# A change to a kernel

A Trainium2 kernel in raw Bass. Each change is traced through the code before it is run; then its result is given, and at the end why.

## The inputs

From the reference program:

~~~python
D_MODEL = 1024
BATCH = 1
SEQ = 512
DEPTH = 1
DEC_BATCH = 1
DEC_SEQ = 1024
PAST_LEN = 128
HEAD_DIM = 64
HQ_A = 8
HKV_A = 2
H_B = 8
D_MIX = (HQ_A + H_B) * HEAD_DIM
SPLITS = (HQ_A * HEAD_DIM,
          HQ_A * HEAD_DIM + HKV_A * HEAD_DIM,
          HQ_A * HEAD_DIM + 2 * HKV_A * HEAD_DIM,
          HQ_A * HEAD_DIM + 2 * HKV_A * HEAD_DIM + H_B * HEAD_DIM,
          HQ_A * HEAD_DIM + 2 * HKV_A * HEAD_DIM + 2 * H_B * HEAD_DIM)
D_IN = HQ_A * HEAD_DIM + 2 * HKV_A * HEAD_DIM + 3 * H_B * HEAD_DIM
WINDOW = 128
BLK = 128
ROPE_THETA = 500000.0
ROT_DIM = HEAD_DIM // 4
GRID_W = 64
NA_ROWS = 8
NA_COLS = 16
NA_QROWS = 2
N_COLBLK = GRID_W // NA_COLS
KEY_COLS = 2 * NA_COLS
N_EXPERTS = 16
CAP_FACTOR = 2
D_EXPERT = 2 * D_MODEL
RMS_EPS = 1e-6
NEG_INF = -1e30
kernel_name = "hymba_window_natten_ec_moe_encoder"
_drawn_inputs = setup_inputs
def setup_inputs(seed: int = 0) -> dict:
    key = jax.random.key(seed)
    ks = jax.random.split(key, 16)
    f32 = jnp.float32
    nrm = lambda k, shape, s: jax.random.normal(k, shape, f32) * s
    return {
        "x_prompt": nrm(ks[0], (BATCH, SEQ, D_MODEL), 1.0),
        "x_sample": nrm(ks[1], (DEC_BATCH, DEC_SEQ, D_MODEL), 1.0),
        "g_attn": 1.0 + nrm(ks[2], (DEPTH, D_MODEL), 0.01),
        "w_in": nrm(ks[3], (DEPTH, D_MODEL, D_IN), D_MODEL ** -0.5),
        "g_out_a": 1.0 + nrm(ks[4], (DEPTH, HQ_A * HEAD_DIM), 0.01),
        "g_out_b": 1.0 + nrm(ks[5], (DEPTH, H_B * HEAD_DIM), 0.01),
        "sink_a": nrm(ks[6], (DEPTH, HQ_A), 0.5),
        "rpb_b": nrm(ks[7], (DEPTH, H_B, 2 * NA_ROWS - 1, 2 * NA_COLS - 1), 0.1),
        "w_out": nrm(ks[8], (DEPTH, D_MIX, D_MODEL), D_MIX ** -0.5),
        "g_ffn": 1.0 + nrm(ks[9], (DEPTH, D_MODEL), 0.01),
        "w_router": nrm(ks[10], (DEPTH, D_MODEL, N_EXPERTS), D_MODEL ** -0.5),
        "w_gate": nrm(ks[11], (DEPTH, N_EXPERTS, D_MODEL, D_EXPERT), D_MODEL ** -0.5),
        "w_up": nrm(ks[12], (DEPTH, N_EXPERTS, D_MODEL, D_EXPERT), D_MODEL ** -0.5),
        "w_down": nrm(ks[13], (DEPTH, N_EXPERTS, D_EXPERT, D_MODEL), D_EXPERT ** -0.5),
        "g_final": 1.0 + nrm(ks[14], (D_MODEL,), 0.01),
    }
def setup_inputs(seed=0):
    import zlib
    import numpy as np
    out = dict(_drawn_inputs(seed))
    spreads = {}
    factors = {'g_attn': 3.62,
     'g_out_a': 7.271,
     'g_out_b': 17.638,
     'sink_a': 64.0,
     'g_ffn': 6.211,
     'g_final': 32.886}
    for name, (base, spread) in spreads.items():
        noise = np.random.default_rng([zlib.crc32(name.encode()), seed]).standard_normal(out[name].shape)
        drawn = base * np.exp(spread * noise) if base else spread * noise
        out[name] = __import__('jax').numpy.asarray(drawn.astype(out[name].dtype))
    for name, factor in factors.items():
        out[name] = (out[name] * factor).astype(out[name].dtype)
    return out
~~~

## The kernel

This version passes the check below. Parts that the changes do not touch are left out, as marked.

~~~python
import numpy as np
from contextlib import ExitStack
import concourse.bass as bass
from concourse import mybir
F32 = mybir.dt.float32
F32R = mybir.dt.float32r
BF16 = mybir.dt.bfloat16
U32 = mybir.dt.uint32
ACT = mybir.ActivationFunctionType
ALU = mybir.AluOpType
AX = mybir.AxisListType
P = 128
D = 1024
DT = D // P
S_TOK, P_TOK = 1024, 512
# ... lines 16 to 20 left out
GROUPS = TOK // GROUP
HD = 64
# ... lines 23 to 27 left out
ROTATED = QA + KA
CHUNKS = QA + KA + QB + KB + V_CHUNKS
# ... lines 30 to 32 left out
SCALE = float(HD) ** -0.5
NEG = -1e30
EXPERTS = 16
DF = 2048
FT = DF // P
S_CAP, P_CAP = 2 * S_TOK // EXPERTS, 2 * P_TOK // EXPERTS
# ... lines 39 to 47 left out
class Values:
    def __init__(self, sample, prompt):
        self.sample, self.prompt = sample, prompt
    def tiles(self, first, n):
        if first < S_TILES:
            return self.sample[:, first:first + n, :]
        return self.prompt[:, first - S_TILES:first - S_TILES + n, :]
# ... lines 55 to 61 left out
def buffers(nc, ctx):
    def sb(name, shape, dt=F32):
        return ctx.enter_context(nc.sbuf_tensor(name, shape, dt))
    def ps(name, shape, dt=F32):
        return ctx.enter_context(nc.psum_tensor(name, shape, dt))
    def sem(name):
        return ctx.enter_context(nc.semaphore(name))
    return sb, ps, sem
def three_pass(nc, out, stationary, moving, first, last):
# ... lines 71 to 73 left out
    return nc.tensor.matmul(out, sl, mh, start=False, stop=last)
# ... lines 75 to 90 left out
def project(nc, d, keep):
    ctx = ExitStack()
    with ctx:
        sb, ps, sem = buffers(nc, ctx)
# ... lines 95 to 104 left out
        ident = sb("pj_ident", [P, P])
        x0_hi = sb("pj_x0_hi", [P, DT, GROUP], F32R)
        x0_lo = sb("pj_x0_lo", [P, DT, GROUP], F32R)
        x_hi, x_lo = [x0_hi, keep.x1_hi, x0_hi], [x0_lo, keep.x1_lo, x0_lo]
# ... lines 109 to 115 left out
        turn_ps = [ps(f"pj_turn{i}", [P, 512]) for i in range(4)]
        out_ps = [ps(f"pj_out{i}", [P, 512]) for i in range(2)]
        v_ps = ps("pj_v", [P, 512])
# ... lines 119 to 140 left out
        N = GROUPS * CHUNKS
# ... lines 142 to 147 left out
        def _(sp):
# ... lines 149 to 163 left out
            sp.dma_start(ident[:], d["ident"]).then_inc(const_in, 16)
# ... lines 165 to 171 left out
            for i in range(N):
                g, n = divmod(i, CHUNKS)
                if i + W_SLOTS < N:
# ... lines 175 to 183 left out
        def _(act):
            def split(i):
# ... lines 186 to 188 left out
                act.activation(w_hi[:, i % W_SLOTS, :, :].rearrange("p j c -> p (j c)"),
                               w[:, i % W_SLOTS, :], ACT.Copy).then_inc(hi_w, 1)
# ... lines 191 to 199 left out
            def high(t):
                g, c = t // G_TILES, t % G_TILES * P
                for h in range(2):
                    act.wait_ge(transposed, 2 * t + h + 1)
                    act.activation(x_hi[g][:, 4 * h:4 * h + 4, c:c + P],
                                   turn_ps[2 * (t % 2) + h][:].rearrange("p (j c) -> p j c", j=4),
                                   ACT.Copy).then_inc(hi_x, 1)
# ... lines 207 to 216 left out
            for i in range(N + 1):
                if 0 < i:
                    act.wait_ge(chunk_done, i)
                    g, q = divmod(i - 1, CHUNKS)
                    src, t0 = out_ps[(i - 1) % 2][:], g * GROUP
                    if q < ROTATED or q == FIRST_V:
                        slot = (q if q < ROTATED else ROTATED) % 2
# ... lines 224 to 227 left out
                        act.activation(raw[:, slot, :], src, ACT.Copy,
                                       scale=SCALE if q < QA else 1.0).then_inc(taken, 1)
                    elif q < ROTATED + QB:
                        dst = keep.q.at(slice(0, P), QA + q - ROTATED, t0, GROUP)
                        act.activation(dst.rearrange("p (s r c) -> p r s c", s=STRIPS, r=Q_ROWS),
                                       src.rearrange("p (r s c) -> p r s c", s=STRIPS, r=Q_ROWS),
                                       ACT.Copy, scale=SCALE).then_inc(taken, 1)
                    elif q < FIRST_V:
                        act.activation(keep.k.at(slice(0, P), KA + q - ROTATED - QB, t0, GROUP), src,
                                       ACT.Copy).then_inc(taken, 1)
                    else:
                        act.activation(keep.vt.at(slice(0, P), q - FIRST_V - 1, t0, GROUP), src,
                                       ACT.Copy).then_inc(taken, 1)
                if i + AHEAD < N:
# ... lines 242 to 247 left out
        def _(dve):
# ... lines 249 to 280 left out
            for i in range(N + 2):
                if i + AHEAD < N:
                    split(i + AHEAD)
                g, q = divmod(i - 1, CHUNKS)
                if i > 0 and q < ROTATED and g < GROUPS:
# ... lines 286 to 295 left out
                    dst = (keep.q.at(slice(0, P), q, g * GROUP, GROUP) if q < QA
                           else keep.k.at(slice(0, P), 0, g * GROUP, GROUP))
# ... lines 298 to 300 left out
                if q == FIRST_V and g < GROUPS:
                    dve.wait_ge(v_turned, g + 1)
                    dve.tensor_copy(keep.v.tiles(g * G_TILES, G_TILES), v_ps[:].rearrange("p (t c) -> p t c", t=G_TILES)).then_inc(v_copied, 1)
                if next_tile(i, 1) is not None:
                    norm(next_tile(i, 1))
                if next_tile(i, 3) is not None:
                    low(next_tile(i, 3))
        @block.tensor
        def _(pe):
            def turn(t):
                pe.wait_ge(normed, t + 1)
                for h in range(2):
                    if t >= 2:
                        pe.wait_ge(lo_x, 2 * (t - 2) + h + 1)
                    for j in range(4):
                        c0 = (4 * h + j) * P
                        last = nc.tensor.transpose(turn_ps[2 * (t % 2) + h][:, j * P:(j + 1) * P],
                                                   xn[:, c0:c0 + P], ident[:])
                    last.then_inc(transposed, 1)
            pe.wait_ge(const_in, 32)
            for t in range(G_TILES):
                turn(t)
            for i in range(N + 1):
                g, n = divmod(i, CHUNKS)
                if i < N:
                    pe.wait_ge(lo_w, i + 1)
                    if i >= 2:
                        pe.wait_ge(taken, i - 1)
                    if n == 0:
                        pe.wait_ge(lo_x, (g + 1) * (2 * G_TILES))
                    s = i % W_SLOTS
                    for j in range(DT):
                        last = three_pass(nc, out_ps[i % 2][:], (w_hi[:, s, j, :], w_lo[:, s, j, :]),
                                          (x_hi[g][:, j, :], x_lo[g][:, j, :]), j == 0, j == DT - 1)
                    last.then_inc(chunk_done, 1)
                g, q = divmod(i - 1, CHUNKS)
                if q == FIRST_V:
                    pe.wait_ge(taken, i)
                    if g:
                        pe.wait_ge(v_copied, g)
                    for t in range(G_TILES):
                        c = slice(t * P, (t + 1) * P)
                        last = nc.tensor.transpose(v_ps[:, c], raw[:, ROTATED % 2, c], ident[:])
                    last.then_inc(v_turned, 1)
                if next_tile(i, 2) is not None:
                    turn(next_tile(i, 2))
WINDOW_KEYS = 3 * P
PAIRS = 4
STRIPS, Q_ROWS, Q_COLS, K_COLS = 4, 8, 16, 32
KEY_COL = [0, 8, 24, 32]
BIAS_STRIPS = [0, 1, 3]
NEAR_KEYS = 12 * K_COLS
V_ROWS = P // K_COLS
NEAR_ROWS = [(0, 0, 12), (8, 4, 12), (0, 0, 8)]
GRID_H = [16, 16, 8]
V_TILES = [(0, V_ROWS * i) for i in range(4)] + [(S_TOK, V_ROWS * i) for i in range(2)]
class Window:
    def __init__(self, tile, first_key, keys, mask_at):
        self.window = True
        self.tile, self.first_key, self.keys, self.mask_at = tile, first_key, keys, mask_at
class Near:
    def __init__(self, number, kind, strip):
        self.window = False
        self.number, self.kind, self.strip = number, kind, strip
        self.group = 0 if kind < 2 else S_TOK
        self.q_row, self.k_row, rows = NEAR_ROWS[kind]
        self.keys = rows * K_COLS
        self.v_tiles = [V_TILES.index((self.group, self.k_row + V_ROWS * i)) for i in range(self.keys // P)]
def attention_blocks():
    window = []
    for first, tiles in ((0, S_TILES), (S_TILES, TILES - S_TILES)):
        for b in range(tiles):
            lo, hi = max(b - 1, 0), min(b + 1, tiles - 1)
            window.append(Window(first + b, first + lo, (hi - lo + 1) * P, (lo - b + 1) * P))
    near = [Near(3 * strip + kind, kind, strip) for strip in range(STRIPS) for kind in range(3)]
    lead = 2
    turns = [b for pair in zip(window[lead:], near) for b in pair]
    return window[:lead] + turns + near[len(window) - lead:]
def attend(nc, d, keep):
    ctx = ExitStack()
    with ctx:
        sb, ps, sem = buffers(nc, ctx)
        blocks = attention_blocks()
        units = [(b, pair, bi) for bi, b in enumerate(blocks) for pair in range(PAIRS)]
# ... lines 385 to 391 stand in the diff
            v_step[near_start[3 * (strip - 1) + i // 2] + 1 + 2 * (i % 2) if strip else n] = n
        bias = sb("at_bias", [P, BIASES, 2 * PAIRS, NEAR_KEYS])
        band = sb("at_band", [P, WINDOW_KEYS])
        sink = sb("at_sink", [P, 2 * PAIRS])
        neg_sink = sb("at_neg_sink", [P, 2 * PAIRS])
        ident = sb("at_ident", [P, P])
        v_stage = sb("at_v_stage", [P, 2, PAIRS, P])
        v_near = sb("at_v_near", [P, V_SLOTS, PAIRS * P])
# ... lines 400 to 410 stand in the diff
        negated = sem("at_negated")
        scored = sem("at_scored")
        added = sem("at_added")
        bounded = sem("at_bounded")
        sink_at = sem("at_sink_at")
        exped = sem("at_exped")
        sink_exped = sem("at_sink_exped")
        summed = sem("at_summed")
        inverted = sem("at_inverted")
        flipped_ps = sem("at_flipped_ps")
        copied = [sem("at_copied_act"), sem("at_copied_dve")]
        v_staged = sem("at_v_staged")
# ... lines 423 to 428 stand in the diff
        @block.sync
        def _(sp):
            def load_bias(n):
                b = blocks[near_start[n] // PAIRS]
                slot, strip = n % BIASES, BIAS_STRIPS.index(1 if b.strip == 2 else b.strip)
                sp.dma_start(bias[:, slot, :, 0:b.keys],
                             d["near_bias"][b.kind, strip][:, :, 0:b.keys]).then_inc(bias_in[slot], 16)
            sp.dma_start(ident[:], d["ident"]).then_inc(const_in, 16)
            sp.dma_start(band[:], d["band"]).then_inc(const_in, 16)
            sp.dma_start(sink[:], d["sink"]).then_inc(const_in, 16)
            for n in range(BIASES):
                load_bias(n)
            for bi, b in enumerate(blocks):
                sp.wait_ge(scaled, PAIRS * (bi + 1))
                if b.window:
                    sp.dma_start(d["o"][b.tile][:, 0:512], o[:, bi % 2, :]).then_inc(stored[bi % 2], 16)
                else:
                    rows = d["o_grid"][(b.group // GRID_W) + b.q_row:(b.group // GRID_W) + b.q_row + Q_ROWS,
                                       b.strip * Q_COLS:(b.strip + 1) * Q_COLS, 512:1024]
                    sp.dma_start(rows, o[:, bi % 2, :]).then_inc(stored[bi % 2], 16)
                    if b.number + BIASES < len(near_start):
                        load_bias(b.number + BIASES)
            for i in range(2):
                sp.wait_ge(stored[i], 16 * len(blocks) // 2)
        @block.gpsimd
        def _(pool):
            def stage_v(n):
                strip, i = divmod(n, len(V_TILES))
                t0 = V_TILES[i][0] + V_TILES[i][1] * GRID_W
                if n >= 2:
                    pool.wait_ge(v_turned, n - 1)
                for c in range(PAIRS):
                    src = keep.vt.at(slice(0, P), c, t0, V_ROWS * GRID_W).rearrange("p (r c) -> p r c", c=GRID_W)
                    pool.tensor_copy(v_stage[:, n % 2, c, :].rearrange("p (r c) -> p r c", c=K_COLS),
                                     src[:, :, KEY_COL[strip]:KEY_COL[strip] + K_COLS]).then_inc(v_staged, 1)
            step_of = {n: u for u, n in v_step.items()}
            for u in range(N):
                for n in step_of:
                    if u == (step_of[n - 2] + 1 if n >= 2 else 0):
                        stage_v(n)
        def v_slots_free(eng, n):
            if n >= V_SLOTS:
                last_block = 3 * (n // len(V_TILES) - 1) - 1
# ... lines 472 to 478 stand in the diff
                    for h in range(2):
                        p = probs[:, (2 * u + h) % PROBS, 0:b.keys]
                        act.activation(p, p, ACT.Exp, bias=neg_top[:, r, h:h + 1],
                                       accum_out=sums[:, r, h:h + 1]).then_inc(exped, 1)
# ... lines 483 to 489 stand in the diff
                    if 2 * v >= FLIPS:
                        act.wait_ge(weighed, v - FLIPS // 2 + 1)
                    act.activation(flipped[:, 2 * v % FLIPS, 0:keys], flip_ps[0][:, 0:keys],
                                   ACT.Copy).then_inc(copied[0], 1)
                if u in v_step:
                    n = v_step[u]
                    act.wait_ge(v_turned, n + 1)
                    v_slots_free(act, n)
                    act.activation(v_near[:, n % V_SLOTS, :], v_ps[n % 2][:], ACT.Copy).then_inc(v_copied, 1)
        @block.vector
        def _(dve):
# ... lines 501 to 507 stand in the diff
                    if not b.window and pair == 0:
                        dve.wait_ge(bias_in[b.number % BIASES], 16 * (b.number // BIASES + 1))
                    for h in range(2):
                        dve.wait_ge(scored, 2 * u + h + 1)
                        if 2 * u + h >= PROBS:
                            dve.wait_ge(flipped_ps, 2 * (u - PROBS // 2 + 1))
                        if b.window:
                            add = band[:, b.mask_at:b.mask_at + b.keys]
                        else:
                            add = bias[:, b.number % BIASES, 2 * pair + h, 0:b.keys]
                        dve.tensor_tensor_reduce(out=probs[:, (2 * u + h) % PROBS, 0:b.keys],
                                                 in0=score[h][:, 0:b.keys], in1=add, scale=1.0, scalar=-3.0e38,
                                                 op0=ALU.add, op1=ALU.max,
                                                 accum_out=top[:, r, h:h + 1]).then_inc(added, 1)
                    dve.wait_ge(added, 2 * u + 2)
                    if b.window:
                        mine = neg_sink[:, 2 * pair:2 * pair + 2]
                        dve.scalar_tensor_tensor(out=neg_top[:, r, :], in0=top[:, r, :], scalar=-1.0, in1=mine,
                                                 op0=ALU.mult, op1=ALU.min).then_inc(bounded, 1)
                        dve.wait_ge(bounded, u + 1)
                        dve.tensor_tensor(at_sink[:, r, :], neg_top[:, r, :], mine,
                                          ALU.subtract).then_inc(sink_at, 1)
                    else:
                        dve.tensor_scalar(neg_top[:, r, :], top[:, r, :], -1.0, None,
                                          ALU.mult).then_inc(bounded, 1)
                if 1 <= u < N + 1:
                    v, r = u - 1, (u - 1) % STATS
                    dve.wait_ge(exped, 2 * v + 2)
                    total = sums
                    if units[v][0].window:
                        dve.wait_ge(sink_exped, window_units[v] + 1)
                        dve.tensor_tensor(den[:, r, :], sums[:, r, :], e_sink[:, r, :],
                                          ALU.add).then_inc(summed, 1)
                        dve.wait_ge(summed, window_units[v] + 1)
                        total = den
                    dve.reciprocal(rden[:, r, :], total[:, r, :]).then_inc(inverted, 1)
                    keys = units[v][0].keys
                    dve.wait_ge(flipped_ps, 2 * v + 2)
                    if 2 * v >= FLIPS:
# ... lines 547 to 556 stand in the diff
                    if b.window:
# ... lines 558 to 571 stand in the diff
                        if u >= 1:
                            pe.wait_ge(added, 2 * (u - 1) + h + 1)
                        rows = slice(h * HD, (h + 1) * HD)
                        if b.window:
                            q = keep.q.at(rows, pair, b.tile * P, P)
                            k = keep.k.at(rows, 0, b.first_key * P, b.keys)
                        else:
                            q0 = b.kind * GROUP + b.strip * P
                            q = keep.q.at(rows, QA + pair, q0, P)
                            k_rows = keep.k.at(rows, KA + pair, b.group + b.k_row * GRID_W, b.keys // K_COLS * GRID_W)
                            k = k_rows.rearrange("p (r c) -> p r c", c=GRID_W)[:, :, KEY_COL[b.strip]:KEY_COL[b.strip] + K_COLS]
                        nc.tensor.matmul(score[h][:, 0:b.keys], q, k, start=True, stop=True).then_inc(scored, 1)
                if 1 <= u < N + 1:
                    v = u - 1
                    for h in range(2):
                        pe.wait_ge(exped, 2 * v + h + 1)
                        if v >= 1:
                            pe.wait_ge(copied[h], v)
                        for c in range(0, units[v][0].keys, P):
# ... lines 591 to 615 stand in the diff
                    if n >= 2:
                        pe.wait_ge(v_copied, n - 1)
                    pe.wait_ge(v_staged, PAIRS * (n + 1))
                    for c in range(PAIRS):
                        last = nc.tensor.transpose(v_ps[n % 2][:, c * P:(c + 1) * P], v_stage[:, n % 2, c, :],
                                                   ident[:])
                    last.then_inc(v_turned, 1)
EARLY_ROUNDS = {TILES - 2: 2, TILES - 1: 3, TILES: 2}
def take_best(dve, route, steps, done, prompt, r):
    found, placed, dropped = steps
    first, width = (PROMPT_AT, P_TOK) if prompt else (0, S_TOK)
    part, c = slice(first, first + EXPERTS), slice(8 * r, 8 * r + 8)
    rows, other = (route.rows[part, i, 0:width] for i in (r % 2, 1 - r % 2))
    if done:
        dve.wait_ge(dropped, done)
    dve.max(route.best[part, c], rows).then_inc(found, 1)
    dve.wait_ge(found, done + 1)
    dve.max_index(route.at[part, c], route.best[part, c], rows).then_inc(placed, 1)
    dve.match_replace(other, route.best[part, c], rows, -2.0).then_inc(dropped, 1)
def mix(nc, d, route):
    ctx = ExitStack()
    with ctx:
        sb, ps, sem = buffers(nc, ctx)
        HALF = D // 2
        w = sb("mx_w", [P, DT, D])
        w_hi = sb("mx_w_hi", [P, DT, D], F32R)
        w_lo = sb("mx_w_lo", [P, DT, D], F32R)
        w_router = sb("mx_w_router", [P, DT, EXPERTS])
        gain_out = sb("mx_gain_out", [P, D])
        gain_ffn = sb("mx_gain_ffn", [P, D])
        ident = sb("mx_ident", [P, P])
        eps = sb("mx_eps", [P, 1])
        o = sb("mx_o", [P, 2, D])
        x = sb("mx_x", [P, 2, D])
        x2 = sb("mx_x2", [P, 2, D])
        h = sb("mx_h", [P, 2, D])
        merged = sb("mx_merged", [P, D])
        m_hi = sb("mx_m_hi", [P, 2, DT, P], F32R)
        m_lo = sb("mx_m_lo", [P, 2, DT, P], F32R)
        ht = sb("mx_ht", [P, DT, P])
        junk = sb("mx_junk", [P, D], BF16)
        ss1, rt1, rs1 = (sb(f"mx_{n}1", [P, 2]) for n in ("ss", "rt", "rs"))
        ss2, rt2, rs2 = (sb(f"mx_{n}2", [P, 1]) for n in ("ss", "rt", "rs"))
        tmp1, tmp2 = sb("mx_tmp1", [P, 3, 2]), sb("mx_tmp2", [P, 3, 1])
        neg_top, e_sum, e_inv = (sb(f"mx_{n}", [P, 1]) for n in ("neg_top", "e_sum", "e_inv"))
        e_aff, aff = sb("mx_e_aff", [P, EXPERTS]), sb("mx_aff", [P, 2, EXPERTS])
        bank = [ps(f"mx_ps{i}", [P, 512]) for i in range(8)]
        const_in = sem("mx_const_in")
        late_in = sem("mx_late_in")
        w_in = [sem(f"mx_w_in{i}") for i in range(DT)]
        ready = sem("mx_ready")
        o_in = [sem(f"mx_o_in{i}") for i in range(2)]
        x_in = [sem(f"mx_x_in{i}") for i in range(2)]
        hi_w, lo_w = sem("mx_hi_w"), sem("mx_lo_w")
        squared = sem("mx_squared")
        root1, root2 = sem("mx_root1"), sem("mx_root2")
        refined = sem("mx_refined")
        normed1, normed2 = sem("mx_normed1"), sem("mx_normed2")
        turned1, turned2 = sem("mx_turned1"), sem("mx_turned2")
        hi_m, lo_m = sem("mx_hi_m"), sem("mx_lo_m")
        projected = sem("mx_projected")
        summed = sem("mx_summed")
        ht_copied = sem("mx_ht_copied")
        routed = sem("mx_routed")
        topped, exped, inverted, shared = (sem(f"mx_{n}") for n in ("topped", "exped", "inverted", "shared"))
        aff_turned, rowed = sem("mx_aff_turned"), sem("mx_rowed")
        choice = [sem(f"mx_{n}") for n in ("found", "placed", "dropped")]
        x2_out = [sem(f"mx_x2_out{i}") for i in range(2)]
        h_out = [sem(f"mx_h_out{i}") for i in range(2)]
        block = ctx.enter_context(nc.Block())
        @block.sync
        def _(sp):
            def load(t):
                sp.wait_ge(normed1, 2 * (t - 1))
                sp.dma_start(o[:, t % 2, :], d["o"][t]).then_inc(o_in[t % 2], 16)
                sp.wait_ge(summed, 2 * (t - 1))
                sp.dma_start(x[:, t % 2, :], d["x_tiles"][t]).then_inc(x_in[t % 2], 16)
            sp.dma_start(o[:, 0, :], d["o"][0]).then_inc(o_in[0], 16)
            sp.dma_start(gain_out[:], d["g_out"]).then_inc(const_in, 16)
            sp.dma_start(ident[:], d["ident"]).then_inc(const_in, 16)
# ... lines 696 to 719 left out
        def _(act):
# ... lines 721 to 727 left out
            for s in range(-1, TILES + 2):
# ... lines 729 to 746 left out
                if 0 <= t < TILES:
                    for k in range(2):
# ... lines 749 to 751 left out
                        act.activation(ht[:, 4 * k:4 * k + 4, :].rearrange("p j c -> p (j c)"),
                                       bank[6 + k][:], ACT.Copy).then_inc(ht_copied, 1)
                t = s + 1
                if t < TILES:
                    for k in range(2):
# ... lines 757 to 759 left out
                        act.activation(m_hi[:, t % 2, 4 * k:4 * k + 4, :].rearrange("p j c -> p (j c)"),
                                       bank[k][:], ACT.Copy).then_inc(hi_m, 1)
                    if t == 0:
                        for j in range(DT):
                            act.wait_ge(w_in[j], 16)
                            act.activation(w_hi[:, j, :], w[:, j, :], ACT.Copy).then_inc(hi_w, 1)
                t = s - 2
                if 0 <= t < TILES:
                    act.wait_ge(aff_turned, t + 1)
                    row, col = (0, t * P) if t < S_TILES else (PROMPT_AT, (t - S_TILES) * P)
                    act.activation(route.rows[row:row + EXPERTS, 0, col:col + P], bank[7][0:EXPERTS, 0:P],
                                   ACT.Copy).then_inc(rowed, 1)
# ... lines 772 to 841 left out
        def _(pe):
            pe.wait_ge(const_in, 32)
            def project(t, k, tiles=range(DT)):
                c = slice(k * HALF, (k + 1) * HALF)
                for j in tiles:
                    if t == 0:
                        pe.wait_ge(lo_w, j + 1)
                    last = three_pass(nc, bank[2 + 2 * (t % 2) + k][:], (m_hi[:, t % 2, j, :], m_lo[:, t % 2, j, :]),
                                      (w_hi[:, j, c], w_lo[:, j, c]), j == 0, j == DT - 1)
                return last
            for s in range(-1, TILES + 2):
# ... lines 853 to 864 left out
                if 0 <= t < TILES:
                    pe.wait_ge(normed2, t + 1)
                    for k in range(2):
# ... lines 868 to 871 left out
                        for j in range(4):
                            c0 = (4 * k + j) * P
                            last = nc.tensor.transpose(bank[6 + k][:, j * P:(j + 1) * P], h[:, t % 2, c0:c0 + P],
                                                       ident[:])
                        last.then_inc(turned2, 1)
# ... lines 877 to 882 left out
                if t < TILES:
                    for k in range(2):
# ... lines 885 to 887 left out
                        for j in range(4):
                            c0 = (4 * k + j) * P
                            last = nc.tensor.transpose(bank[k][:, j * P:(j + 1) * P], merged[:, c0:c0 + P],
                                                       ident[:])
                        last.then_inc(turned1, 1)
# ... lines 893 to 897 left out
                if 0 <= t < TILES:
                    pe.wait_ge(ht_copied, 2 * (t + 1))
                    for j in range(DT):
                        last = nc.tensor.matmul(bank[6][:, 0:EXPERTS], ht[:, j, :], w_router[:, j, :],
                                                start=j == 0, stop=j == DT - 1)
                    last.then_inc(routed, 1)
                t = s - 2
                if 0 <= t < TILES:
# ... lines 906 to 908 left out
                    nc.tensor.transpose(bank[7][0:EXPERTS, 0:P], aff[:, t % 2, :],
                                        ident[:]).then_inc(aff_turned, 1)
ROWS = PROMPT_AT + EXPERTS
LATE_ROUNDS = (S_CAP + P_CAP) // 8 - sum(EARLY_ROUNDS.values())
# ... lines 913 to 916 left out
        self.at_f, self.bank = at_f, bank
    READY = 6
def choose(dve, route, ch):
    early = sum(EARLY_ROUNDS.values())
# ... lines 921 to 936 left out
def turn_choice(nc, pe, route, ch, ident):
    at, best = ch.bank
    pe.wait_ge(ch.steps[0], LATE_ROUNDS)
    nc.tensor.transpose(best[:, 0:ROWS], route.best[:], ident[0:ROWS, 0:ROWS]).then_inc(ch.turned, 1)
    pe.wait_ge(ch.floated, 1)
    nc.tensor.transpose(at[:, 0:ROWS], ch.at_f[:], ident[0:ROWS, 0:ROWS]).then_inc(ch.turned, 1)
# ... lines 943 to 949 left out
def experts(nc, d, route):
    ctx = ExitStack()
    with ctx:
        sb, ps, sem = buffers(nc, ctx)
        SLOTS, AHEAD = 4, 3
# ... lines 955 to 957 left out
        ident = sb("ex_ident", [P, P])
# ... lines 959 to 984 left out
        gate_ps = [ps(f"ex_gate_ps{i}", [P, WIDE]) for i in range(2)]
        up_ps = [ps(f"ex_up_ps{i}", [P, WIDE]) for i in range(2)]
        down_ps = [ps(f"ex_down_ps{i}", [P, WIDE]) for i in range(2)]
        turn_ps = [ps(f"ex_turn_ps{i}", [P, WIDE]) for i in range(2)]
# ... lines 989 to 1015 left out
        def _(sp):
            sp.dma_start(ident[:], d["ident"]).then_inc(const_in, 16)
# ... lines 1018 to 1074 left out
        def _(act):
            def split(n0, c):
                act.wait_ge(w_in[c % SLOTS], n0 * (16 // SLOTS) + 16 * (c // SLOTS + 1))
                act.activation(w_hi[:, c % SLOTS, :], w[:, c % SLOTS, :], ACT.Copy).then_inc(hi_w, 1)
            def high_x(fills, i):
                src, hi, _ = x_parts(i)
                act.wait_ge(x_turned, fills + i + 1)
                act.activation(hi, src, ACT.Copy).then_inc(hi_x, 1)
# ... lines 1083 to 1086 left out
            with act.Fori(0, EXPERTS) as e:
                quarters, halves = e * QUARTERS, e * HALVES
                for c in range(W_CHUNKS + 1):
                    act.wait_ge(chunk_done, e * W_CHUNKS + c + START)
                    if c in GATE_STEP:
# ... lines 1092 to 1095 left out
                        act.activation(gate_low[:], gate_ps[1][P_CAP:P, :], ACT.Copy).then_inc(gate_lowered, 1)
                    if c in UP_STEP:
                        act.activation(up_low[:], up_ps[1][P_CAP:P, :], ACT.Copy).then_inc(up_lowered, 1)
                    if c in DOWN_STEP:
# ... lines 1100 to 1105 left out
                        act.activation(y_low[:], y_ps[k][1][P_CAP:P, :], ACT.Copy).then_inc(y_lowered, 1)
                        act.activation(y_s[:, k * WIDE:(k + 1) * WIDE], y_ps[k][0][:], ACT.Copy,
# ... lines 1108 to 1116 left out
                    if c - 1 in TURN_CHUNK:
                        q = TURN_CHUNK.index(c - 1)
                        for group in range(2):
                            src, hi, _ = h_parts(q, group)
                            act.wait_ge(h_turned, quarters * 2 + 2 * q + group + 1)
                            act.activation(hi, src, ACT.Copy).then_inc(hi_h, 1)
# ... lines 1123 to 1183 left out
        def _(pe):
            def turn_x(i):
                for j in range(DT if i == 2 else 4):
                    c = slice((4 * (i % 2) + j) * P, (4 * (i % 2) + j + 1) * P)
                    if i < 2:
                        last = nc.tensor.transpose(turn_ps[i][:, j * P:(j + 1) * P], x_s[:, c], ident[:])
                    else:
                        last = nc.tensor.transpose(turn_ps[0][:, j * P_CAP:(j + 1) * P_CAP], x_p[:, c],
                                                   ident[0:P_CAP, 0:P_CAP])
                last.then_inc(x_turned, 1)
# ... lines 1194 to 1197 left out
            turn_choice(nc, pe, route, ch, ident)
# ... lines 1199 to 1203 left out
            with pe.Fori(0, EXPERTS) as e:
                quarters, halves = e * QUARTERS, e * HALVES
                def multiply(c, out, sample, prompt, first_row, rows):
                    slot = c % SLOTS
                    for r in range(ROWS4):
                        n = first_row + r
                        hi, lo = (x[:, slot, r * WIDE:(r + 1) * WIDE] for x in (w_hi, w_lo))
# ... lines 1211 to 1217 left out
                        last = nc.tensor.matmul(out[1][:], both, lo, start=False, stop=stop)
                    last.then_inc(chunk_done, 1)
                pe.wait_ge(lo_x, (e + 1) * FILLS)
                for c in range(W_CHUNKS):
# ... lines 1222 to 1239 left out
                    if c in TURN_CHUNK:
# ... lines 1241 to 1244 left out
                        for group, (hid, rows) in enumerate(((hid_s, S_CAP), (hid_p, P_CAP))):
                            for j in range(4):
                                last = nc.tensor.transpose(turn_ps[group][:, j * rows:(j + 1) * rows],
                                                           hid[:, j * P:(j + 1) * P], ident[0:rows, 0:rows])
                            last.then_inc(h_turned, 1)
# ... lines 1250 to 1258 left out
def finish(nc, d):
    ctx = ExitStack()
    with ctx:
        sb, ps, sem = buffers(nc, ctx)
# ... lines 1263 to 1305 left out
def program(nc, d):
# ... lines 1307 to 1314 left out
    with ExitStack() as outer:
        sb, _, _ = buffers(nc, outer)
# ... lines 1317 to 1324 left out
        keep = Heads(Tokens(q_s, q_p), Tokens(k_s, k_p), Values(v_s, v_p), Tokens(vt_s, vt_p), x1_hi, x1_lo)
        project(nc, d, keep)
        attend(nc, d, keep)
    with ExitStack() as outer:
        sb, _, _ = buffers(nc, outer)
# ... lines 1330 to 1339 left out
def columns():
# ... lines 1341 to 1343 left out
    out = [span(qa0 + HD * c, HD) + span(qa0 + HD * (c + 4), HD) for c in range(QA)]
# ... lines 1345 to 1352 left out
def constants():
# ... lines 1354 to 1359 left out
    for p in range(P):
        dd = p % HD
# ... lines 1362 to 1368 left out
    c["ident"] = np.eye(P, dtype=np.float32)
# ... lines 1370 to 1417 left out
~~~

## The check

Each version is built for the chip and then run in the instruction-level simulator with its race detector on. The run must end, and the outputs must be finite and agree with the reference within bounds. A version can fail by a data race, a semaphore race, a deadlock, NaN or inf, wrong values, a read of memory that it has not written, or a refusal by the build. The simulator fills memory that was never written with NaN and refuses most reads of bytes that still belong to an earlier tile. The race detector takes semaphore waits and drains, with what follows from them, as order. Queue order serves between TensorE's matmuls and transposes, except in the row-tile case below; on another engine it does not order a compute instruction's write after an earlier compute instruction's read, whatever the distance. It also counts as data races, when nothing orders them, two engines on one PSUM bank and 32-partition quadrant, reads included; two matmuls from different row tiles of one tiling mode into one bank and quadrant; and two Pool instructions in which different Q7 cores both read or both write the same 16 partitions, the cores being counted from each operand's start partition. A wait on an engine's compute instruction covers its earlier compute instructions. Most reads of SBUF or PSUM bytes last written under another tensor's name are refused, padding included.

## Change 1, to the kernel above

~~~diff
--- before.py
+++ after.py
@@ -385,7 +385,7 @@
         N = len(units)
         window_units = [sum(x[0].window for x in units[:u]) for u in range(N)]
         near_start = {b.number: PAIRS * bi for bi, b in enumerate(blocks) if not b.window}
-        PROBS, STATS, FLIPS, OUTS, BIASES, V_SLOTS = 6, 4, 6, 2, 3, 2 * len(V_TILES)
+        PROBS, STATS, FLIPS, BIASES, V_SLOTS = 6, 4, 6, 3, 2 * len(V_TILES)
         v_step = {}
         for n in range(STRIPS * len(V_TILES)):
             strip, i = divmod(n, len(V_TILES))
@@ -400,11 +400,13 @@
         probs = sb("at_probs", [P, PROBS, NEAR_KEYS])
         flipped = sb("at_flipped", [P, FLIPS, NEAR_KEYS])
         o = sb("at_o", [P, 2, 512])
+        o_turn = sb("at_o_turn", [P, 2, P])
         top, neg_top, at_sink, e_sink, sums, den, rden = (
             sb(f"at_{n}", [P, STATS, 2]) for n in ("top", "neg_top", "at_sink", "e_sink", "sums", "den", "rden"))
         score = [ps(f"at_score{h}", [P, 512]) for h in range(2)]
         flip_ps = [ps(f"at_flip{h}", [P, 512]) for h in range(2)]
-        out_ps = [ps(f"at_out{i}", [P, 512]) for i in range(OUTS)]
+        mixed_ps = ps("at_mixed", [P, 512])
+        out_ps = ps("at_out", [P, 512])
         v_ps = [ps(f"at_v{i}", [P, 512]) for i in range(2)]
         const_in = sem("at_const_in")
         bias_in = [sem(f"at_bias_in{i}") for i in range(BIASES)]
@@ -423,6 +425,8 @@
         v_turned = sem("at_v_turned")
         v_copied = sem("at_v_copied")
         weighed = sem("at_weighed")
+        o_copied = sem("at_o_copied")
+        o_turned = sem("at_o_turned")
         scaled = sem("at_scaled")
         stored = [sem(f"at_stored{i}") for i in range(2)]
         block = ctx.enter_context(nc.Block())
@@ -472,7 +476,13 @@
                 eng.wait_ge(weighed, near_start[last_block] + PAIRS)
         @block.scalar
         def _(act):
-            for u in range(N + 1):
+            for u in range(N + 3):
+                if u >= 3:
+                    v = u - 3
+                    act.wait_ge(weighed, v + 1)
+                    if v >= 2:
+                        act.wait_ge(o_turned, v - 1)
+                    act.activation(o_turn[:, v % 2, :], mixed_ps[:, 0:P], ACT.Copy).then_inc(o_copied, 1)
                 if u < N:
                     b, r = units[u][0], u % STATS
                     act.wait_ge(bounded, u + 1)
@@ -483,7 +493,7 @@
                     if b.window:
                         act.wait_ge(sink_at, window_units[u] + 1)
                         act.activation(e_sink[:, r, :], at_sink[:, r, :], ACT.Exp).then_inc(sink_exped, 1)
-                if u >= 1:
+                if 1 <= u < N + 1:
                     v = u - 1
                     keys = units[v][0].keys
                     act.wait_ge(flipped_ps, 2 * v + 1)
@@ -501,7 +511,7 @@
             dve.wait_ge(const_in, 48)
             dve.tensor_scalar(neg_sink[:], sink[:], -1.0, None, ALU.mult).then_inc(negated, 1)
             dve.wait_ge(negated, 1)
-            for u in range(N + 2):
+            for u in range(N + 3):
                 if u < N:
                     b, pair, bi = units[u]
                     r = u % STATS
@@ -547,10 +557,10 @@
                         dve.wait_ge(weighed, v - FLIPS // 2 + 1)
                     dve.tensor_copy(flipped[:, (2 * v + 1) % FLIPS, 0:keys],
                                     flip_ps[1][:, 0:keys]).then_inc(copied[1], 1)
-                if u >= 2:
-                    v, r = u - 2, (u - 2) % STATS
+                if u >= 3:
+                    v, r = u - 3, (u - 3) % STATS
                     b, pair, bi = units[v]
-                    dve.wait_ge(weighed, v + 1)
+                    dve.wait_ge(o_turned, v + 1)
                     dve.wait_ge(inverted, v + 1)
                     if pair == 0 and bi >= 2:
                         dve.wait_ge(stored[bi % 2], 16 * (bi // 2))
@@ -558,14 +568,14 @@
                         dst = o[:, bi % 2, :].rearrange("p (h c e) -> p h c e", h=2, c=PAIRS)[:, :, pair, :]
                     else:
                         dst = o[:, bi % 2, pair * P:(pair + 1) * P].rearrange("p (h e) -> p h e", h=2)
-                    own = out_ps[v % OUTS][:, 0:2 * (P + HD)].rearrange("p (h x) -> p h x", h=2)[:, :, 0:HD]
+                    own = out_ps[:, 0:P].rearrange("p (h e) -> p h e", h=2)
                     dve.tensor_tensor(dst, own,
                                       rden[:, r, :].unsqueeze(2).broadcast_to([P, 2, HD]),
                                       ALU.mult).then_inc(scaled, 1)
         @block.tensor
         def _(pe):
             pe.wait_ge(const_in, 48)
-            for u in range(N + 2):
+            for u in range(N + 3):
                 if u < N:
                     b, pair, bi = units[u]
                     for h in range(2):
@@ -591,25 +601,33 @@
                             last = nc.tensor.transpose(flip_ps[h][:, c:c + P],
                                                        probs[:, (2 * v + h) % PROBS, c:c + P], ident[:])
                         last.then_inc(flipped_ps, 1)
-                if u >= 2:
+                if u >= 3:
+                    v = u - 3
+                    pe.wait_ge(o_copied, v + 1)
+                    if v >= 1:
+                        pe.wait_ge(scaled, v)
+                    nc.tensor.transpose(out_ps[:, 0:P], o_turn[:, v % 2, :],
+                                        ident[:]).then_inc(o_turned, 1)
+                if 2 <= u < N + 2:
                     v = u - 2
                     b, pair, bi = units[v]
                     if not b.window and pair == 0:
                         pe.wait_ge(v_copied, len(V_TILES) * (b.strip + 1))
-                    if v >= OUTS:
-                        pe.wait_ge(scaled, v - OUTS + 1)
+                    if v >= 1:
+                        pe.wait_ge(o_copied, v)
                     for h in range(2):
                         pe.wait_ge(copied[h], v + 1)
-                        tiles = b.keys // P
-                        for i in range(tiles):
+                    tiles = b.keys // P
+                    for i in range(tiles):
+                        for h in range(2):
                             if b.window:
-                                values = keep.v.tiles(b.first_key + i, 1)[:, 0, :]
+                                values = keep.v.tiles(b.first_key + i, 1)[:, 0, h * HD:(h + 1) * HD]
                             else:
                                 slot = (len(V_TILES) * b.strip + b.v_tiles[i]) % V_SLOTS
-                                values = v_near[:, slot, pair * P:(pair + 1) * P]
-                            last = nc.tensor.matmul(out_ps[v % OUTS][:, h * P:(h + 1) * P],
+                                values = v_near[:, slot, pair * P + h * HD:pair * P + (h + 1) * HD]
+                            last = nc.tensor.matmul(mixed_ps[h * HD:(h + 1) * HD, 0:P], values,
                                                     flipped[:, (2 * v + h) % FLIPS, i * P:(i + 1) * P],
-                                                    values, start=i == 0, stop=i == tiles - 1)
+                                                    start=i == 0, stop=i == tiles - 1, tile_position=(0, h * HD))
                     last.then_inc(weighed, 1)
                 if u in v_step:
                     n = v_step[u]
~~~

### Trace

1. Diff, hunk by hunk.
 - `OUTS` leaves the constants line; `PROBS`, `STATS`, `FLIPS`, `BIASES`, `V_SLOTS` keep their values.
 - New SBUF `o_turn` [128, 2, 128] fp32. The two `out_ps` banks become one `mixed_ps` and one `out_ps`.
 - New semaphores `o_copied`, `o_turned`.
 - ACT: loop to N+3; the head copies `mixed_ps[:, 0:P]` to `o_turn[:, v % 2, :]` for v = u-3; the flip copy is guarded by `1 <= u < N + 1`.
 - DVE: loop to N+3; scaling moves from v = u-2 to v = u-3, waits `o_turned` instead of `weighed`, and reads `out_ps[:, 0:P]` as (h e).
 - PE: loop to N+3; new transpose of `o_turn` into `out_ps` for v = u-3; weighing keeps v = u-2, swaps stationary and moving, and writes `mixed_ps[h*64:(h+1)*64, 0:128]` with `tile_position=(0, h * HD)`, loops i outside h.

2. Space. PSUM: 2 score, 2 flip, 1 mixed, 1 out, 2 v = 8 banks, as before (2+2+2+2). SBUF grows by 2·128·4 = 1024 bytes per partition. The sizes of the `keep` tensors are in omitted lines, so the total cannot be formed; growth is small.

3. Arithmetic. Does the swapped product mean the same? Before, the result was flipped.T @ values = [query, 128], with `own` taking columns 0:64 for h=0 and 192:256 for h=1, that is values columns 64:128 of the second product. Now lhsT = values columns h·64..h·64+63 [128 keys, 64], rhs = flipped [128 keys, 128 queries], giving [64, 128 queries] at partitions h·64. After copy and transpose, `out_ps[query, h*64+e]`, which `rearrange("p (h e)")` reads properly. `rden` is per query partition, and queries are again partitions at scaling. For near blocks `pair * P + h * HD` picks the same half. Values agree.

4. Legality of the matmul. K = 128, M = 64, N = 128, output start partitions 0 and 64. The Trainium skill's tensor engine page says the column tile must match the output's start partition at 0/32/64/96, and the row position the operands' start partition. Both operands start at partition 0, outputs at 0 and 64: positions (0,0) and (0,64) match. Output is fp32, 512 bytes of one bank. `flipped` and `v_near` are fp32; the dtype of `keep.v` is in omitted lines, but it met the same partner `flipped` before, so the pair is unchanged.

5. Accumulation bits. With i outside h, two groups are open in one bank: i=0 h=0 start, i=0 h=1 start, i=1 h=0 accumulate. Does the second start wipe the first? The skill's PSUM page gives the zero region as the bank times the quadrants written: h=0 covers quadrants 0,1; h=1 covers 2,3. They are disjoint, so both partial sums survive. Both tiles use all 128 rows, hence no two different row tiles share the bank.

6. `mixed_ps` handoff. PE for unit v waits `o_copied >= v`, that is, copies of units 0..v-1. ACT waits `weighed >= v+1` before reading; the increment sits on the last matmul, h=1 of the last tile, and the wait covers earlier ones. Unit 0: PE at u=2 has no wait, ACT copies at u=3. Unit 1: PE at u=3 waits `o_copied >= 1`. No PE write meets an ACT read on the bank. All 128×128 elements are written before the read.

7. `o_turn` and `out_ps`. ACT for v=2 writes slot 0 after `o_turned >= 1`, the transpose of unit 0, which read slot 0. PE waits `o_copied >= v+1` before reading. PE for v=1 writes `out_ps` after `scaled >= 1`, unit 0's read. DVE waits `o_turned >= v+1`. The scaling op has one PSUM input and one SBUF input, which is allowed. The ACT copy from PSUM to SBUF is legal as well.

8. Deadlock? In iteration u, PE first scores u (needs DVE u-1 `added`), then flips u-1 (needs ACT u-1 exps and the copies of unit u-2), then the transpose needs `o_copied >= u-2`, from the head of ACT u. That head needs `weighed >= u-2`, issued at PE u-1, and `o_turned >= u-4`, from PE u-2. It sits before the exp of u, so it does not depend on DVE u. `scaled >= u-3` comes from the end of DVE u-1, which needs `o_turned >= u-3` from PE u-1. Weighing u-2 needs `o_copied >= u-2`, the same ACT head. DVE u's tail needs `o_turned >= u-2` from PE u. Every edge goes back an iteration or to an earlier place in the same one.

9. Last trips. u = N: ACT head copies N-3, flip copy N-1; PE weighs N-2. u = N+1: PE transposes N-2, weighs N-1. u = N+2: ACT copies N-1, PE transposes N-1, DVE scales N-1. `scaled` reaches N, so the stores at `PAIRS * (bi + 1)` complete. The guards stop flips at N.

10. Statistics ring of 4, now read one iteration later. Is `rden` slot v%4 overwritten by unit v+4 unordered? Read at DVE v+3, written at DVE v+5. Queue order on DVE does not count for this. At DVE v+4 the tail waits `o_turned >= v+2`; PE's transpose of unit v+1 waited `scaled >= v+1`, which is the read of unit v. So the order exists, also for v = N-5: DVE iteration N-1 waits `o_turned >= N-3`, and PE had waited `scaled >= N-4`. The reciprocal at iteration N follows it.

11. Other ring members. `den` is read by the reciprocal of v, whose `inverted` wait is at DVE v+3, before the write at v+5. `sums` and `e_sink` are rewritten by ACT after `bounded` of unit v+4, which covers DVE's earlier reads. `neg_top` and `at_sink` are rewritten by DVE after the `exped` and `sink_exped` waits of v+1. None relied on the removed waits.

12. `flipped` reuse: unit v+3 writes after `weighed >= v+1` on both copiers, and weighing still reads before that increment. `v_near`: for n = 12, `last_block` = 2, ACT waits `weighed >= near_start[2] + 4`. PE weighs that block's last unit at near_start[2]+5, needing only the ACT head; the reuse step is at near_start[3]+1, at least that iteration. PE weighs before its v step, so no cycle appears.

13. `o` slots: the `stored` wait at pair 0 remains before the write, and SP waits `scaled`. The shift by one unit alters nothing there.

14. Weighing up. No fault stands in the printed lines. The riskiest accesses are the two interleaved groups in `mixed_ps`, closed by disjoint quadrants, and the later `rden` read, closed by `pe.wait_ge(scaled, v)` through `dve.wait_ge(o_turned, v + 1)`. What remains is the builder's treatment of an explicit 64-wide fp32 column tile and the unseen SBUF total. The forecast is a pass.

Verdict before the run: it passes the check (chance of passing: 86 in 100).

### Result

The version passed the check. It also gave the right result on a Trainium2 chip.

## Why change 1 passed

A near version failed with a data race:

~~~text
PsumBankConflict: PSUM bank conflict (core 0): PE WRITE(at_out0) and the earlier DVE READ(at_out0) both use PSUM bank 4, partitions 0-31, and nothing orders them: the earlier instruction is DVE instruction #260 and engine PE is only synchronized with DVE instructions through #259.
Prior Instruction I-3876 : DVE TensorTensor wait:S[at_inverted]>=1 out=[dt.float32@at_o_set:[[1024, 128], [256, 2], [1, 64]]] in=[dt.float32@at_out0_set+128:[[512, 128], [1, 128]], dt.float32@at_rden_set:[[8, 128], [1, 2], [0, 64]]] op=AluOpType.mult  update:S[at_scaled]++1
[cut]
~~~

From that version to this one (the hunks that bear on the fault; one other is left out):

~~~diff
--- before.py
+++ after.py
@@ -406,5 +406,6 @@
         score = [ps(f"at_score{h}", [P, 512]) for h in range(2)]
         flip_ps = [ps(f"at_flip{h}", [P, 512]) for h in range(2)]
-        out_ps = [ps(f"at_out{i}", [P, 512]) for i in range(OUTS)]
+        mixed_ps = ps("at_mixed", [P, 512])
+        out_ps = ps("at_out", [P, 512])
         v_ps = [ps(f"at_v{i}", [P, 512]) for i in range(2)]
         const_in = sem("at_const_in")
@@ -482,5 +483,5 @@
                     if v >= 2:
                         act.wait_ge(o_turned, v - 1)
-                    act.activation(o_turn[:, v % 2, :], out_ps[v % OUTS][:, 0:P], ACT.Copy).then_inc(o_copied, 1)
+                    act.activation(o_turn[:, v % 2, :], mixed_ps[:, 0:P], ACT.Copy).then_inc(o_copied, 1)
                 if u < N:
                     b, r = units[u][0], u % STATS
@@ -568,5 +569,5 @@
                     else:
                         dst = o[:, bi % 2, pair * P:(pair + 1) * P].rearrange("p (h e) -> p h e", h=2)
-                    own = out_ps[v % OUTS][:, P:2 * P].rearrange("p (h e) -> p h e", h=2)
+                    own = out_ps[:, 0:P].rearrange("p (h e) -> p h e", h=2)
                     dve.tensor_tensor(dst, own,
                                       rden[:, r, :].unsqueeze(2).broadcast_to([P, 2, HD]),
@@ -604,7 +605,7 @@
                     v = u - 3
                     pe.wait_ge(o_copied, v + 1)
-                    if v >= OUTS:
-                        pe.wait_ge(scaled, v - OUTS + 1)
-                    nc.tensor.transpose(out_ps[v % OUTS][:, P:2 * P], o_turn[:, v % 2, :],
+                    if v >= 1:
+                        pe.wait_ge(scaled, v)
+                    nc.tensor.transpose(out_ps[:, 0:P], o_turn[:, v % 2, :],
                                         ident[:]).then_inc(o_turned, 1)
                 if 2 <= u < N + 2:
@@ -613,6 +614,6 @@
                     if not b.window and pair == 0:
                         pe.wait_ge(v_copied, len(V_TILES) * (b.strip + 1))
-                    if v >= OUTS:
-                        pe.wait_ge(o_copied, v - OUTS + 1)
+                    if v >= 1:
+                        pe.wait_ge(o_copied, v)
                     for h in range(2):
                         pe.wait_ge(copied[h], v + 1)
@@ -625,5 +626,5 @@
                                 slot = (len(V_TILES) * b.strip + b.v_tiles[i]) % V_SLOTS
                                 values = v_near[:, slot, pair * P + h * HD:pair * P + (h + 1) * HD]
-                            last = nc.tensor.matmul(out_ps[v % OUTS][h * HD:(h + 1) * HD, 0:P], values,
+                            last = nc.tensor.matmul(mixed_ps[h * HD:(h + 1) * HD, 0:P], values,
                                                     flipped[:, (2 * v + h) % FLIPS, i * P:(i + 1) * P],
                                                     start=i == 0, stop=i == tiles - 1, tile_position=(0, h * HD))
~~~

The weak spot is that the output now crosses PSUM twice. PE weighs into PSUM, ACT copies that to `o_turn`, PE transposes into PSUM again, and DVE reads it.

The near version put both results in one bank, `out_ps[v % OUTS]`: weighing in `0:P`, the transpose in `P:2 * P`. Unit 2's weighing waited `o_copied >= 1`, which covers ACT's read of unit 0. Nothing before it waited for DVE's scaling of unit 0, because the transpose of unit 1 had no `scaled` wait at all. The message names that DVE read of `at_out0` at +128, with `at_inverted>=1`, so unit 0. The PE write is likely unit 2's weighing; the message does not name its unit.

Disjoint columns do not help. The check's rule and the Trainium skill's PSUM page go by bank and quadrant.

Here `mixed_ps` is touched only by PE and ACT, and `pe.wait_ge(o_copied, v)` orders each weighing after the copy of unit v-1. `out_ps` is touched only by PE and DVE, and `pe.wait_ge(scaled, v)` orders each transpose after the scaling of unit v-1. ACT and DVE read after `weighed` and `o_turned`.

The interleaved groups in `mixed_ps` keep their sums because, by the PSUM page, a start clears only the quadrants written: 0 and 1 for h=0, 2 and 3 for h=1.

The trace in hindsight. The forecast was right. Steps 6 and 7 decided it by giving each bank its two engines and both waits; step 5 closed the accumulation bits.

Step 12 is false in "needing only the ACT head": weighing also waits `copied[h] >= v + 1`, and for h=0 that comes from ACT's flip copy at iteration v+1. With unit near_start[2]+3, this is iteration near_start[2]+4, before the slot reuse at near_start[3]+1, so the conclusion stands.

Step 2 left the SBUF total open and step 4 the dtype of `keep.v`, both in omitted lines. The pass settles the fit, the operand pair and the explicit column tile for the build, and the chip gave the right result.

To carry over. When a change adds a second PSUM result for another engine to read, list every engine that touches each bank and check that the next write into it waits for the last read by each of them, even where the columns are disjoint.
